# A change to a kernel

A Trainium2 kernel in raw Bass. Each change is traced through the code before it is run; then its result is given, and at the end why.

## The inputs

From the reference program:

~~~python
D_MODEL = 1024
BATCH = 1
SEQ = 512
DEPTH = 2
EXPAND = 2
D_INNER = EXPAND * D_MODEL
HEAD_DIM = 64
ROPE_THETA = 500000.0
ROPE_DIM = HEAD_DIM // 4
BLOCK = 128
EPS = 1e-6
DA_WIDTH = D_INNER // 2
DA_VDIM = 2 * HEAD_DIM
DA_HEADS = DA_WIDTH // DA_VDIM
HG_WIDTH = D_INNER - DA_WIDTH
HG_EXPAND = 128
HG_HEADS = HG_WIDTH // HG_EXPAND
HG_CHUNK = 64
SW_HEADS = D_INNER // HEAD_DIM
SW_KV_HEADS = SW_HEADS // 8
SW_WINDOW = 128
N_EVEN = (DEPTH + 1) // 2
N_ODD = DEPTH // 2
EVEN_SIZES = (DA_WIDTH, DA_WIDTH, DA_WIDTH, DA_WIDTH,
              HG_WIDTH, HG_WIDTH, HG_WIDTH, HG_WIDTH, HG_WIDTH)
ODD_SIZES = (D_INNER, SW_KV_HEADS * HEAD_DIM, SW_KV_HEADS * HEAD_DIM, D_INNER)
EVEN_IN = sum(EVEN_SIZES)
ODD_IN = sum(ODD_SIZES)
kernel_name = "hybrid_diffattn_hgrn2_swa_encoder"
_drawn_inputs = setup_inputs
def setup_inputs(seed: int = 0) -> dict:
    key = jax.random.key(seed)
    ks = jax.random.split(key, 16)
    f32 = jnp.float32
    nrm = lambda k, shp, sc: jax.random.normal(k, shp, f32) * sc
    return {
        "x": nrm(ks[0], (BATCH, SEQ, D_MODEL), 1.0),
        "norm_even": 1.0 + nrm(ks[1], (N_EVEN, D_MODEL), 0.02),
        "w_in_even": nrm(ks[2], (N_EVEN, D_MODEL, EVEN_IN), D_MODEL ** -0.5),
        "lambda_qk": nrm(ks[3], (N_EVEN, 4, HEAD_DIM), 0.1),
        "subln_w": 1.0 + nrm(ks[4], (N_EVEN, DA_VDIM), 0.02),
        "hgrn_norm_w": 1.0 + nrm(ks[5], (N_EVEN, HG_EXPAND), 0.02),
        "hgrn_lb_logits": nrm(ks[6], (2, N_EVEN, HG_WIDTH), 0.5),
        "w_out_even": nrm(ks[7], (N_EVEN, D_INNER, D_MODEL), D_INNER ** -0.5),
        "norm_odd": 1.0 + nrm(ks[8], (N_ODD, D_MODEL), 0.02),
        "w_in_odd": nrm(ks[9], (N_ODD, D_MODEL, ODD_IN), D_MODEL ** -0.5),
        "sink_logits": nrm(ks[10], (N_ODD, SW_HEADS), 0.5),
        "w_out_odd": nrm(ks[11], (N_ODD, D_INNER, D_MODEL), D_INNER ** -0.5),
        "final_norm": 1.0 + nrm(ks[12], (D_MODEL,), 0.02),
    }
def setup_inputs(seed=0):
    import zlib
    import numpy as np
    out = dict(_drawn_inputs(seed))
    spreads = {}
    factors = {'norm_even': 3.165,
     'lambda_qk': 8.0,
     'subln_w': 8.0,
     'hgrn_norm_w': 6.455,
     'norm_odd': 8.0,
     'sink_logits': 8.0,
     'final_norm': 2.893}
    for name, (base, spread) in spreads.items():
        noise = np.random.default_rng([zlib.crc32(name.encode()), seed]).standard_normal(out[name].shape)
        drawn = base * np.exp(spread * noise) if base else spread * noise
        out[name] = __import__('jax').numpy.asarray(drawn.astype(out[name].dtype))
    for name, factor in factors.items():
        out[name] = (out[name] * factor).astype(out[name].dtype)
    return out
~~~

## The kernel

This version passes the check below. Parts that the changes do not touch are left out, as marked.

~~~python
from contextlib import ExitStack
import numpy as np
import concourse.bass as bass
from concourse import mybir
ALU = mybir.AluOpType
ACT = mybir.ActivationFunctionType
AX_X = mybir.AxisListType.X
F32 = mybir.dt.float32
F32R = mybir.dt.float32r
BF16 = mybir.dt.bfloat16
U8 = mybir.dt.uint8
P = 128
SEQ = 512
DM = 1024
KT = DM // P
DI = 2 * DM
HD = 64
ROPE = HD // 4
NC = SEQ // P
HEADS = 8
PAIRS = 16
# ... lines 22 to 25 left out
SCALE = HD ** -0.5
LAM_INIT = 0.8 - 0.6 * 1.0
EPS = 1e-6
MASKED = -1e30
EXP_LOG = "natural_log_exp_and_others"
DMA = 16
SWAP = list(range(ROPE // 2, ROPE)) + list(range(ROPE // 2)) + list(range(ROPE, 32))
class Count:
    def __init__(self, sem, per=0, lead=0, unit=1):
        self.sem, self.per, self.lead, self.unit = sem, per, lead, unit
    def at(self, h, n):
        return self.unit * (self.lead + self.per * h + n)
    def due(self, h, n):
        return not isinstance(self.at(h, n), int) or self.at(h, n) > 0
# ... lines 40 to 47 stand in the diff
        return self.t[at]
def split_product(pe, out, hi, lo, moving_hi, moving_lo, start, stop):
    pe.matmul(out, hi, moving_hi, start=start, stop=False)
# ... lines 51 to 78 stand in the diff
    def __init__(self, nc, ctx, name, xT, w, scaled, rstd, hH, hL):
        sem = lambda s: Count(ctx.enter_context(nc.semaphore(f"{name}_{s}")))
        self.scaled_to, self.high, self.low = map(sem, ("scaled", "high", "low"))
        self.xT, self.w, self.scaled, self.rstd, self.hH, self.hL = xT, w, scaled, rstd, hH, hL
    def highs(self, act):
        for k in range(KT):
            act.wait_ge(self.scaled_to.sem, self.scaled_to.at(0, k + 1))
            act.activation(self.hH[:, k], self.scaled[:, k % 2], ACT.Copy).then_inc(self.high.sem, 1)
    def scale(self, dve):
        for k in range(KT + 1):
            if k < KT:
                if k >= 2:
                    dve.wait_ge(self.high.sem, self.high.at(0, k - 1))
                    dve.wait_ge(self.low.sem, self.low.at(0, k - 1))
                dve.scalar_tensor_tensor(out=self.scaled[:, k % 2], in0=self.xT[:, k], scalar=self.w[:, k:k + 1],
                                         in1=self.rstd, op0=ALU.mult, op1=ALU.mult).then_inc(self.scaled_to.sem, 1)
            if k >= 1:
                dve.wait_ge(self.high.sem, self.high.at(0, k))
                dve.tensor_tensor(self.hL[:, k - 1], self.scaled[:, (k - 1) % 2], self.hH[:, k - 1].bitcast(F32),
                                  ALU.subtract).then_inc(self.low.sem, 1)
    def project(self, pe, parts, banks):
        for k in range(KT):
            pe.wait_ge(self.low.sem, self.low.at(0, k + 1))
            for (w_hi, w_lo), bank in zip(parts, banks):
                mm = split_product(pe, bank[:], w_hi[:, k], w_lo[:, k], self.hH[:, k], self.hL[:, k],
# ... lines 104 to 115 stand in the diff
        parts = sb("parts", [P, 2, SEQ], F32R)
# ... lines 117 to 123 left out
        vt = sb("vt", [P, SEQ])
# ... lines 125 to 132 left out
        soft = sb("soft", [P, 2, SEQ])
        decay = sb("decay", [P, 2, SEQ])
        scaled = sb("scaled", [P, 2, 2, SEQ])
        attT = sb("attT", [P, 2560])
# ... lines 137 to 143 left out
        att = attT[:, 0:NC * SEQ].rearrange("p (s t) -> p s t", s=NC)
        att_diag = attT[:, :].rearrange("p (c w) -> p c w", w=SEQ + P)[:, :, 0:P]
# ... lines 146 to 152 stand in the diff
        x_landed = [sem(f"x_landed{i}", unit=DMA) for i in range(2)]
        landed = sem("constants_landed", unit=DMA)
# ... lines 155 to 157 left out
        ready = sem("constants_ready")
        lam_steps = sem("lambda_steps")
        w_in_sem = [sem(f"weights{i}_landed", 3, 1, unit=DMA) for i in range(3)]
        w_high, w_low = sem("weights_high", 9, 3), sem("weights_low", 9, 3)
# ... lines 162 to 165 left out
        summed = sem("decays_summed", 2 * NC)
# ... lines 167 to 171 left out
        squared = sem("squared", 2, -1)
        rooted = sem("rooted", 2, -1)
# ... lines 174 to 179 left out
        place_go = sem("place_go")
# ... lines 181 to 187 stand in the diff
        def bank_of(n):
            return PB[(n - 1) % 3], (n - 1) // 3 + 1
        def near(ap, l, first=0):
# ... lines 191 to 202 left out
        def final(h, first=HEADS - 1):
# ... lines 204 to 206 left out
        def out_bank(h, j):
            if final(h, HEADS):
                return (O, o_use(h, j // 2 + 2)) if j % 2 == 0 else (W, j // 2 + 1)
            if final(h) and j >= 4:
                return {4: (W, 3), 5: (PB[1], 3), 6: (W, 4), 7: (PB[2], 3)}[j]
# ... lines 212 to 218 stand in the diff
            sp.dma_start(eye[:], eye_d).then_inc(x_landed[0].sem, DMA)
            for i in range(2):
                for a in range(2):
                    part = x[2 * a * P:2 * (a + 1) * P, i * SEQ:(i + 1) * SEQ].rearrange("(t p) d -> p t d", p=P)
                    sp.dma_start(x_tiles[a][:, :, i * SEQ:(i + 1) * SEQ], part).then_inc(x_landed[i].sem, DMA)
# ... lines 224 to 227 left out
            def load(h, n):
                if w_low.due(h, n - 3):
                    sp.wait_ge(w_low.sem, w_low.at(h, n - 3))
                sp.sem_inc(load_go.sem, 1)
                head = h + 1 if n > 6 else h
                col = SECTION[(n - 1) % 9 + 1] * DM + head * P
                s = (n + 2) % 3
                sp.dma_start(w_raw[s][:], w_cols[:, :, bass.ds(col, P)]).then_inc(w_in_sem[s].sem, DMA)
# ... lines 236 to 242 stand in the diff
                sp.sem_inc(load_go.sem, 1)
                row = m * DM + h * P
                sp.dma_start(o_raw[:], w_out[bass.ds(row, P), :]).then_inc(o_in.sem, DMA)
# ... lines 246 to 253 left out
            def move_k(h):
                sp.wait_ge(roped.sem, roped.at(h, 10))
                for c in range(2):
                    for twice in range(2):
                        sp.dma_start(ks[HD * twice:HD * twice + HD, c, :, :].bitcast(F32),
                                     parts[HD * c:HD * c + HD, :, :].bitcast(F32)).then_inc(k_moved.sem, DMA)
# ... lines 260 to 265 left out
            def iteration(h, last):
# ... lines 267 to 276 left out
                if not last:
                    load(h, 12)
                    move_q(h)
                    move_k(h)
            iteration(0, False)
# ... lines 282 to 287 stand in the diff
            pe.sem_inc(W.full.sem, 1)
            for k in range(KT):
# ... lines 290 to 293 left out
                for t in range(NC):
                    mm = pe.transpose(S[k % 2][:, t * P:(t + 1) * P], x_tiles[t // 2][:, t % 2, k * P:(k + 1) * P],
# ... lines 296 to 302 stand in the diff
                    pe.wait_ge(w_low.sem, w_low.at(h, n))
# ... lines 304 to 456 left out
# ... lines 457 to 463 stand in the diff
            for k in range(0, KT, 2):
                act.wait_ge(x_turned.sem, x_turned.at(0, k + 1))
                act.activation(xT[:, k], S[0][:], ACT.Copy).then_inc(x_kept[0].sem, 1)
# ... lines 467 to 472 left out
            def high(h, n):
                s = (n + 2) % 3
                act.wait_ge(w_in_sem[s].sem, w_in_sem[s].at(h, (n + 2) // 3))
                bank, use = bank_of(n - 3)
                if bank.full.due(h, use):
                    act.wait_ge(bank.full.sem, bank.full.at(h, use))
                act.activation(w_hi[s][:], w_raw[s][:], ACT.Copy).then_inc(w_high.sem, 1)
# ... lines 480 to 503 left out
            def root(h, use, n):
                act.wait_ge(T.full.sem, T.full.at(h, use))
                if (y_da if n == 1 else y_hg).due(h, 0 if n == 1 else 1):
                    act.wait_ge((y_da if n == 1 else y_hg).sem, (y_da if n == 1 else y_hg).at(h, 0 if n == 1 else 1))
                act.activation(rstd[:], T[:], ACT.Ln, bias=eps, scale=1.0 / P).then_inc(T.free.sem, 1)
                act.wait_ge(T.free.sem, T.free.at(h, use))
                act.activation(rstd[:], rstd[:], ACT.Exp, scale=-0.5).then_inc(rooted.sem, 1)
# ... lines 511 to 521 left out
            def keep_values(h, use, into, out_use):
                act.wait_ge(T.full.sem, T.full.at(h, use))
                if O.full.due(h, out_use):
                    act.wait_ge(O.full.sem, O.full.at(h, out_use))
                act.activation(into[:, :, :].rearrange("p c f -> p (c f)"), T[:], ACT.Copy).then_inc(T.free.sem, 1)
# ... lines 527 to 531 left out
            def silu(h, n, into):
                bank, use = bank_of(n)
                act.wait_ge(bank.full.sem, bank.full.at(h, use))
                act.activation(into[:], bank[:], ACT.Silu).then_inc(bank.free.sem, 1)
# ... lines 536 to 579 left out
            def keep_vt(h, n, turned_use):
# ... lines 581 to 584 left out
                act.activation(vt[:], bank[:], ACT.Copy).then_inc(bank.free.sem, 1)
# ... lines 586 to 592 stand in the diff
            act.activation(lam_e, lam_e, ACT.Exp).then_inc(lam_steps.sem, 1)
            high(0, 1)
# ... lines 595 to 598 left out
            def iteration(h, first, last):
# ... lines 600 to 627 left out
                silu(h, 6, gate_a)
                act.preload_act_table_set(EXP_LOG)
# ... lines 630 to 636 stand in the diff
# ... lines 637 to 661 left out
            root(HEADS, 0, 1)
# ... lines 663 to 670 stand in the diff
            dve.sem_inc(W.free.sem, 1)
            for at, value in ((ones, 1.0), (eps, EPS), (gf[:, :, 0:1], 0.0), (gb[:, :, 0:1], 0.0)):
                dve.memset(at, value).then_inc(ready.sem, 1)
# ... lines 674 to 856 left out
            def low(h, n):
                s = (n + 2) % 3
                dve.wait_ge(w_high.sem, w_high.at(h, n))
                dve.tensor_tensor(w_lo[s][:], w_raw[s][:], w_hi[s][:].bitcast(F32),
                                  ALU.subtract).then_inc(w_low.sem, 1)
# ... lines 862 to 879 left out
            def iteration(h, first, last):
# ... lines 881 to 910 left out
# ... lines 911 to 917 stand in the diff
# ... lines 918 to 951 left out
# ... lines 952 to 966 stand in the diff
        o_hi, o_lo = sb("o_hi2", [P, 2, DM], F32R), sb("o_lo2", [P, 2, DM], F32R)
        y = sb("y2", [P, 2, 2, SEQ], F32R)
        parts = sb("parts2", [P, 2, SEQ], F32R)
# ... lines 970 to 974 left out
        summed = sb("summed", [P, SEQ])
        spread = sb("spread", [P, 2 * NC, HD])
        gate = sb("gate2", [P, 2, SEQ])
        gated = sb("gated", [P, 2, SEQ])
        vt = sb("vt2", [P, SEQ])
        turned = sb("turned2", [P, 2, SEQ])
        soft = sb("soft2", [P, 2, SEQ])
        small = sb("small2", [P, 64])
        sink, neg_sink = sb("sink", [P, 2 * PAIRS]), sb("neg_sink", [P, 2 * PAIRS])
        row_squares, row_rstd = sb("row_squares", [P, NC, 2]), sb("row_rstd", [P, NC])
        band_raw = sb("band_raw", [P, 2, P])
        band, eye_b = sb("band", [P, 2, P], BF16), sb("eye_b", [P, P], BF16)
        w_final = soft[:, :, :].rearrange("p a t -> p (a t)")
        rows = [w[:, :, :].rearrange("p k c -> p (k c)") for w in w_raw]
# ... lines 989 to 1012 stand in the diff
# ... lines 1013 to 1015 left out
        row_turned, row_squared, row_rooted = ([sem(f"pair{p}_rows_{what}") for p in range(2)]
# ... lines 1017 to 1023 stand in the diff
                 (1, 0): ((PB[0], 4), (T[0], 9)), (1, 1): ((T[1], 9), (PB[1], 3))}
        TWO = {(0, 0): (O, 4), (0, 2): (S[0], 9), (0, 4): (S[1], 9), (0, 6): (W, 11),
               (1, 0): (PB[0], 4), (1, 2): (T[0], 9), (1, 4): (T[1], 9), (1, 6): (PB[1], 3)}
# ... lines 1027 to 1033 stand in the diff
            lo, hi = max(0, t - 1), min(NC - 1, t + 1)
# ... lines 1035 to 1037 left out
        def turn_of(half, steady):
            return 5 * half + 1 if steady else 10
# ... lines 1040 to 1057 stand in the diff
                    sp.wait_ge(o_low.sem, o_low.at(h, m - 1))
                sp.sem_inc(load_go.sem, 1)
                row = m * DM + h * P
                sp.dma_start(o_raw[:, m], w_out[bass.ds(row, P), :]).then_inc(o_in[m].sem, DMA)
            def load_last(m):
                s, n = m, 3 + m
                sp.wait_ge(w_low.sem, w_low.at(HEADS - 1, n - SLOTS))
                row = m * DM + (HEADS - 1) * P
                sp.dma_start(w_raw[s][:, :, :].rearrange("p k c -> p (k c)"),
                             w_out[row:row + P, :]).then_inc(w_in_sem[s].sem, DMA)
            def move_q(h, half, roped_to):
                sp.wait_ge(roped.sem, roped.at(h, roped_to))
                for c in range(2):
                    for i in range(2):
                        sp.dma_start(qs[HD * i:HD * i + HD, half, c, :].bitcast(F32),
                                     parts[HD * c:HD * c + HD, i, :].bitcast(F32)).then_inc(q_moved.sem, DMA)
            def move_k(g, roped_to):
                sp.wait_ge(roped.sem, roped.at(0, roped_to))
                for c in range(2):
                    to = ks[:, (2 * g + c) * 2 * SEQ:(2 * g + c + 1) * 2 * SEQ].rearrange("p (i t) -> p i t", i=2)
# ... lines 1078 to 1088 stand in the diff
# ... lines 1089 to 1105 left out
            iteration(0, True, False)
# ... lines 1107 to 1114 stand in the diff
                    sp.wait_ge(kept.sem, kept.at(0, 2 * t + i + 1))
                    sp.dma_start(out[t * P:(t + 1) * P, i * SEQ:(i + 1) * SEQ],
                                 rows[t][:, i * SEQ:(i + 1) * SEQ]).then_inc(stores.sem, DMA)
            sp.wait_ge(stores.sem, stores.at(0, 2 * NC))
        @block.tensor
        def _(pe):
            def proj(h, n, first=0, end=KT):
                bank, use = bank_of(n)
                if first == 0:
                    if w_low.due(h, n):
# ... lines 1125 to 1131 stand in the diff
                if end == KT:
# ... lines 1133 to 1189 left out
            def turn_values(g):
                pe.wait_ge(PB[1].free.sem, PB[1].free.at(0, g - 2))
                if v_kept.due(0, g):
                    pe.wait_ge(v_kept.sem, v_kept.at(0, g))
# ... lines 1194 to 1200 stand in the diff
            proj(0, -1)
            turn_values(1)
            proj(0, 0)
            pe.wait_ge(ready.sem, ready.at(0, 3))
            pe.wait_ge(v_kept.sem, v_kept.at(0, 2))
            pe.wait_ge(k_moved.sem, k_moved.at(0, 8))
            def half_step(h, half, group, group_before, zeroth, last):
                n = 1 if half == 0 else 3
                before, h_before = 1 - half, (h if half else h - 1)
# ... lines 1210 to 1265 left out
                    mm.then_inc(bank.full.sem, 1)
            def add_first_part(j, bank):
                pe.wait_ge(y_low.sem, y_low.at(HEADS - 1, 1))
                pe.wait_ge(w_low.sem, w_low.at(HEADS - 1, 3))
                split_product(pe, bank[:], w_hi[0][:, j], w_lo[0][:, j], parts[:, 0], parts[:, 1],
                              False, True).then_inc(bank.full.sem, 1)
            def two_tiles(p, j):
                h, (bank, use) = HEADS - 1, TWO[p, j]
                pe.wait_ge(pair_low.sem, pair_low.at(0, p + 1))
                pe.wait_ge(w_low.sem, w_low.at(h, 4))
                pe.wait_ge(bank.free.sem, bank.free.at(h, use - 1))
                for i in range(2):
                    to = bank[:, pair(i)]
                    if j < 6:
                        split_product(pe, to, w_hi[0][:, j + i], w_lo[0][:, j + i], parts[:, 0, pair(p)],
                                      parts[:, 1, pair(p)], True, False)
                    mm = split_product(pe, to, w_hi[1][:, j + i], w_lo[1][:, j + i], y[:, 1, 0, pair(p)],
                                       y[:, 1, 1, pair(p)], j >= 6, True)
                mm.then_inc(bank.full.sem, 1)
            def last_values(t):
                lo, n = window(t)
                if t == 2:
                    pe.wait_ge(PB[1].free.sem, PB[1].free.at(HEADS - 1, 1))
# ... lines 1289 to 1359 left out
        @block.scalar
# ... lines 1361 to 1370 stand in the diff
                act.wait_ge(o_in[m].sem, o_in[m].at(h, 1))
                act.wait_ge(W.full.sem, W.full.at(h, 10))
                act.activation(o_hi[:, m], o_raw[:, m], ACT.Copy).then_inc(o_high.sem, 1)
            def soft_max(h, half, t):
                _, n = window(t)
# ... lines 1376 to 1397 left out
            def high_y(h, half):
                act.wait_ge(scaled_y.sem, scaled_y.at(h, half + 1))
                act.wait_ge(W.full.sem, W.full.at(h, 10))
                act.activation(y[:, half, 0], gated[:, half], ACT.Copy).then_inc(y_high.sem, 1)
            def exp_sink(h, half):
# ... lines 1403 to 1434 stand in the diff
                if not first:
                    high_turn(h_before, before, 3)
# ... lines 1437 to 1440 left out
                if half:
                    high(h, 4)
                    high(h, 5)
                soft_max(h, half, 0)
# ... lines 1445 to 1451 stand in the diff
                if not half:
                    high(h, 3)
# ... lines 1454 to 1532 left out
# ... lines 1533 to 1544 stand in the diff
# ... lines 1545 to 1547 left out
                dve.tensor_tensor(turned[:, 0], bank[:], rope[:, 0], ALU.mult).then_inc(roped.sem, 1)
# ... lines 1549 to 1579 left out
            def keep_values(g):
                dve.wait_ge(v_high.sem, v_high.at(0, g + 1))
                dve.tensor_tensor(v[:, :, 2 * g:2 * g + 2, 1], T[0][:].rearrange("p (c e f) -> p c e f", e=2, f=HD),
                                  v[:, :, 2 * g:2 * g + 2, 0].bitcast(F32), ALU.subtract).then_inc(v_kept.sem, 1)
# ... lines 1584 to 1616 left out
            def add_out(h, js, use):
                for j in js:
                    dve.wait_ge(W.full.sem, W.full.at(h, use))
                    dve.wait_ge(W.free.sem, W.free.at(h, use - 1))
# ... lines 1621 to 1627 stand in the diff
            def low_out(h, m):
# ... lines 1629 to 1644 stand in the diff
                out = lambda j: zeroth or add_out(h, [4 * half + j], 5 * half + 2 + j)
                if not first:
# ... lines 1647 to 1670 left out
# ... lines 1671 to 1676 stand in the diff
# ... lines 1677 to 1679 left out
                if last:
                    low(h, 4)
                elif not half:
# ... lines 1683 to 1688 stand in the diff
# ... lines 1689 to 1804 left out
def hybrid_encoder(nc, x, norm_even, w_in_even, lambda_qk, subln_w, hgrn_norm_w, w_out_even, norm_odd, w_in_odd,
                   sink_logits, w_out_odd, final_norm, rope_d, levels_d, eye_d, band_d, out):
    with ExitStack() as ctx:
        sb = lambda name, shape, dt=F32: ctx.enter_context(nc.sbuf_tensor(name, shape, dt))
        xT = sb("xT", [P, KT, SEQ])
        eye, ones, eps = sb("eye", [P, P]), sb("ones", [P, P]), sb("eps", [P, 1])
        rope = sb("rope", [P, 2, SEQ])
# ... lines 1812 to 1823 stand in the diff
    ang = np.arange(SEQ, dtype=f32)[None, :] * inv[:, None].astype(f32)
    cos, sin = np.cos(ang).astype(f32), np.sin(ang).astype(f32)
    rope = np.zeros((P, 2, SEQ), f32)
# ... lines 1827 to 1836 left out
    band = np.stack([np.where(k >= q, 0.0, MASKED), np.where(k <= q, 0.0, MASKED)], 1).astype(f32)
# ... lines 1838 to 1862 left out
~~~

## The check

Each version is built for the chip and then run in the instruction-level simulator with its race detector on. The run must end, and the outputs must be finite and agree with the reference within bounds. A version can fail by a data race, a semaphore race, a deadlock, NaN or inf, wrong values, a read of memory that it has not written, or a refusal by the build. The simulator fills memory that was never written with NaN and refuses most reads of bytes that still belong to an earlier tile. The race detector takes semaphore waits and drains, with what follows from them, as order. Queue order serves between TensorE's matmuls and transposes, except in the row-tile case below; on another engine it does not order a compute instruction's write after an earlier compute instruction's read, whatever the distance. It also counts as data races, when nothing orders them, two engines on one PSUM bank and 32-partition quadrant, reads included; two matmuls from different row tiles of one tiling mode into one bank and quadrant; and two Pool instructions in which different Q7 cores both read or both write the same 16 partitions, the cores being counted from each operand's start partition. A wait on an engine's compute instruction covers its earlier compute instructions. Most reads of SBUF or PSUM bytes last written under another tensor's name are refused, padding included.

## Change 1, to the kernel above

~~~diff
--- before.py
+++ after.py
@@ -40,8 +40,8 @@
 def chunked(ap, width=P):
     return ap.rearrange("p (c w) -> p c w", w=width)
 class Bank:
-    def __init__(self, nc, ctx, name, per=0, lead=0):
-        self.t = ctx.enter_context(nc.psum_tensor(f"bank_{name}", [P, SEQ], F32))
+    def __init__(self, nc, ctx, name, per=0, lead=0, tensor=None):
+        self.t = ctx.enter_context(nc.psum_tensor(f"bank_{name}", [P, SEQ], F32)) if tensor is None else tensor
         self.full = Count(ctx.enter_context(nc.semaphore(f"{name}_full")), per, lead)
         self.free = Count(ctx.enter_context(nc.semaphore(f"{name}_free")), per, lead)
     def __getitem__(self, at):
@@ -51,28 +51,30 @@
     pe.matmul(out, hi, moving_lo, start=False, stop=False)
     return pe.matmul(out, lo, moving_hi, start=False, stop=stop)
 class Root:
-    def __init__(self, nc, ctx, name, xT, ones, eps, squares, rstd, bank):
+    def __init__(self, nc, ctx, name, xT, ones, eps, squares, rstd):
         sem = lambda s: Count(ctx.enter_context(nc.semaphore(f"{name}_{s}")))
         self.squared, self.added, self.summed = map(sem, ("squared", "added", "summed"))
         self.logged, self.rooted = map(sem, ("logged", "rooted"))
-        self.xT, self.ones, self.eps, self.squares, self.rstd, self.bank = xT, ones, eps, squares, rstd, bank
+        self.xT, self.ones, self.eps, self.squares, self.rstd = xT, ones, eps, squares, rstd
     def square(self, act, k):
-        if k >= 4:
-            act.wait_ge(self.added.sem, self.added.at(0, max(1, k - 4)))
-        act.activation(self.squares[k % 4], self.xT[:, k], ACT.Square).then_inc(self.squared.sem, 1)
+        slots = len(self.squares)
+        if k >= slots:
+            act.wait_ge(self.added.sem, self.added.at(0, max(1, k - slots)))
+        act.activation(self.squares[k % slots], self.xT[:, k], ACT.Square).then_inc(self.squared.sem, 1)
     def add(self, dve, k):
         dve.wait_ge(self.squared.sem, self.squared.at(0, k + 1))
         if k == 1:
             dve.tensor_tensor(self.rstd, self.squares[0], self.squares[1], ALU.add).then_inc(self.added.sem, 1)
         else:
             dve.wait_ge(self.added.sem, self.added.at(0, k - 1))
-            dve.tensor_tensor(self.rstd, self.rstd, self.squares[k % 4], ALU.add).then_inc(self.added.sem, 1)
-    def sum(self, pe):
+            dve.tensor_tensor(self.rstd, self.rstd, self.squares[k % len(self.squares)],
+                              ALU.add).then_inc(self.added.sem, 1)
+    def sum(self, pe, bank):
         pe.wait_ge(self.added.sem, self.added.at(0, KT - 1))
-        pe.matmul(self.bank[:], self.ones, self.rstd, start=True, stop=True).then_inc(self.summed.sem, 1)
-    def root(self, act):
+        pe.matmul(bank[:], self.ones, self.rstd, start=True, stop=True).then_inc(self.summed.sem, 1)
+    def root(self, act, bank):
         act.wait_ge(self.summed.sem, self.summed.at(0, 1))
-        act.activation(self.rstd, self.bank[:], ACT.Ln, bias=self.eps, scale=1.0 / DM).then_inc(self.logged.sem, 1)
+        act.activation(self.rstd, bank[:], ACT.Ln, bias=self.eps, scale=1.0 / DM).then_inc(self.logged.sem, 1)
         act.wait_ge(self.logged.sem, self.logged.at(0, 1))
         act.activation(self.rstd, self.rstd, ACT.Exp, scale=-0.5).then_inc(self.rooted.sem, 1)
 class Scale:
@@ -104,12 +106,41 @@
                                    k == 0, k == KT - 1)
                 if k == KT - 1:
                     mm.then_inc(bank.full.sem, 1)
+class Unscaled:
+    def __init__(self, nc, ctx, name, xT, w, hH, hL):
+        sem = lambda s: Count(ctx.enter_context(nc.semaphore(f"{name}_{s}")))
+        self.high, self.low = map(sem, ("high", "low"))
+        self.xT, self.w, self.hH, self.hL = xT, w, hH, hL
+    def split_high(self, act, k):
+        act.activation(self.hH[:, k], self.xT[:, k], ACT.Copy, scale=self.w[:, k:k + 1]).then_inc(self.high.sem, 1)
+    def split_low(self, dve, k):
+        dve.wait_ge(self.high.sem, self.high.at(0, k + 1))
+        dve.scalar_tensor_tensor(out=self.hL[:, k], in0=self.xT[:, k], scalar=self.w[:, k:k + 1],
+                                 in1=self.hH[:, k].bitcast(F32), op0=ALU.mult,
+                                 op1=ALU.subtract).then_inc(self.low.sem, 1)
+class Handover:
+    def __init__(self, nc, ctx, xT, wn, ones, eps, rstd):
+        self.hH = ctx.enter_context(nc.sbuf_tensor("hH", [P, KT, SEQ], F32R))
+        self.hL = ctx.enter_context(nc.sbuf_tensor("hL", [P, KT, SEQ], F32R))
+        tensors = [ctx.enter_context(nc.psum_tensor(f"bank_proj{b}", [P, SEQ], F32)) for b in range(2)]
+        self.tensors = tensors
+        self.PB = [Bank(nc, ctx, f"odd_proj{b}", 2, 2 + b, tensors[b]) for b in range(2)]
+        self.raw = Unscaled(nc, ctx, "unscaled", xT, wn[:, 1], self.hH, self.hL)
+        self.rms = Root(nc, ctx, "rms_next", xT, ones, eps, None, rstd)
+        self.w_landed = [Count(ctx.enter_context(nc.semaphore(f"odd_weights{i}_landed")), 1,
+                               (1, 1, 2, 1)[i], DMA) for i in range(4)]
+    def project(self, pe, w_hi, w_lo, bank, tiles):
+        for k in tiles:
+            pe.wait_ge(self.raw.low.sem, self.raw.low.at(0, k + 1))
+            mm = split_product(pe, bank[:], w_hi[:, k], w_lo[:, k], self.hH[:, k], self.hL[:, k], k == 0, k == KT - 1)
+            if k == KT - 1:
+                mm.then_inc(bank.full.sem, 1)
 def even_layer(nc, w_raw, w_hi, w_lo, wn, rstd, xT, eye, ones, rope, eps, x, w_in, w_out, norm, lam, subln, hgw,
-               rope_d, levels_d, eye_d, w_in_next, norm_next):
+               rope_d, levels_d, eye_d, w_in_next, norm_next, over):
     with ExitStack() as ctx:
         sb = lambda name, shape, dt=F32: ctx.enter_context(nc.sbuf_tensor(name, shape, dt))
         sem = lambda name, *a, **k: Count(ctx.enter_context(nc.semaphore(name)), *a, **k)
-        hH, hL = sb("hH", [P, KT, SEQ], F32R), sb("hL", [P, KT, SEQ], F32R)
+        hH, hL = over.hH, over.hL
         o_raw = sb("o_raw", [P, DM])
         o_hi, o_lo = sb("o_hi", [P, 2, DM], F32R), sb("o_lo", [P, 2, DM], F32R)
         y = sb("y", [P, 2, 2, SEQ], F32R)
@@ -146,7 +177,7 @@
         key_sum = attT[:, NC * SEQ:2560]
         mask_raw = scaled[:, :, :, :].rearrange("p a b t -> p (a b t)")[:, 0:LEVELS * P].rearrange(
             "p (l t) -> p l t", t=P)
-        PB = [Bank(nc, ctx, f"proj{b}", 3, 1) for b in range(3)]
+        PB = [Bank(nc, ctx, f"proj{b}", 3, 1, (*over.tensors, None)[b]) for b in range(3)]
         S = [Bank(nc, ctx, "score0", 10, 0), Bank(nc, ctx, "score1", 9, 0)]
         O, W = Bank(nc, ctx, "out", 6, -4), Bank(nc, ctx, "wide", 4, -3)
         T = Bank(nc, ctx, "turn", 8, 0)
@@ -181,7 +212,8 @@
         load_go = sem("load_go")
         near_exp, near_scaled = sem("near_decays", LEVELS), sem("near_scaled", LEVELS)
         squares = (turned[:, 0], turned[:, 1], decay[:, 0], decay[:, 1])
-        rms, rms_next = (Root(nc, ctx, name, xT, ones, eps, squares, rstd[:], T) for name in ("rms", "rms_next"))
+        rms, rms_next = Root(nc, ctx, "rms", xT, ones, eps, squares, rstd[:]), over.rms
+        rms_next.squares = [chunked(attT[:, 0:4 * SEQ], SEQ)[:, i] for i in range(4)] + list(squares)
         nrm = Scale(nc, ctx, "norm_even", xT, wn[:, 0], soft, rstd[:], hH, hL)
         w_cols, w_next = (w.rearrange("(k p) n -> p k n", p=P) for w in (w_in, w_in_next))
         SECTION = {1: 5, 2: 6, 3: 7, 4: 4, 5: 8, 6: 3, 7: 0, 8: 1, 9: 2}
@@ -212,7 +244,7 @@
             return (W, j // 2 + 1) if j % 2 == 0 else (O, j // 2 + 2)
         last_hi = ks[:, :, :, :].rearrange("p c i t -> p (c i t)").rearrange("p (m d) -> p m d", m=2)
         last_lo = [tile[:, :, :].rearrange("p i t -> p (i t)") for tile in (qs, parts)]
-        last_y = hH[:, 0:2]
+        last_y = w_hi[2][:, :, :].rearrange("p k c -> p (k c)").rearrange("p (i t) -> p i t", i=2)
         block = ctx.enter_context(nc.Block())
         @block.sync
         def _(sp):
@@ -236,7 +268,12 @@
             def load_next(n):
                 sp.wait_ge(w_low.sem, w_low.at(HEADS - 1, n - 3))
                 s, col = n - 7, ODD_FIRST[n - 7]
-                sp.dma_start(w_raw[s][:], w_next[:, :, col:col + P]).then_inc(w_in_sem[s].sem, DMA)
+                count = over.w_landed[s] if n == 9 else w_in_sem[s]
+                sp.dma_start(w_raw[s][:], w_next[:, :, col:col + P]).then_inc(count.sem, DMA)
+            def load_odd(i):
+                sp.wait_ge(w_low.sem, w_low.at(HEADS - 1, 7 + i))
+                col = (DI + 3 * P, 0)[i]
+                sp.dma_start(w_raw[i][:], w_next[:, :, col:col + P]).then_inc(over.w_landed[i].sem, DMA)
             def load_out(h, m):
                 if o_low.due(h, m):
                     sp.wait_ge(o_low.sem, o_low.at(h, m))
@@ -282,6 +319,8 @@
             with sp.Fori(1, HEADS - 1) as h:
                 iteration(h, False)
             iteration(HEADS - 1, True)
+            for i in range(2):
+                load_odd(i)
         @block.tensor
         def _(pe):
             pe.sem_inc(O.full.sem, 1)
@@ -296,7 +335,7 @@
                                       eye[:])
                 mm.then_inc(x_turned.sem, 1)
             pe.wait_ge(ready.sem, ready.at(0, 4))
-            rms.sum(pe)
+            rms.sum(pe, T)
             def proj(h, n, first=0, end=KT):
                 bank, use = bank_of(n)
                 if first == 0:
@@ -457,7 +496,8 @@
             sum_squares(HEADS, 0, 1)
             out_tiles(HEADS - 1, [6, 7])
             out_tiles(HEADS, range(8))
-            rms_next.sum(pe)
+            over.project(pe, w_hi[0], w_lo[0], over.PB[0], range(KT))
+            over.project(pe, w_hi[1], w_lo[1], over.PB[1], range(2))
         @block.scalar
         def _(act):
             act.preload_act_table_set(EXP_LOG)
@@ -586,7 +626,7 @@
             high(0, -2)
             high(0, -1)
             act.wait_ge(ready.sem, ready.at(0, 4))
-            rms.root(act)
+            rms.root(act, T)
             nrm.highs(act)
             high(0, 0)
             act.wait_ge(lam_steps.sem, lam_steps.at(0, 2))
@@ -630,7 +670,8 @@
                 if not last:
                     keep_mix(h, 3)
                 high_out(h, 0)
-                high(h, 9)
+                if not last:
+                    high(h, 9)
                 square(h, 6, 2)
                 keep_far(h, 1)
                 near_decays(h, 0)
@@ -663,8 +704,8 @@
             for j in range(KT):
                 bank, use = out_bank(HEADS, j)
                 act.wait_ge(bank.free.sem, bank.free.at(HEADS, use))
+                over.raw.split_high(act, j)
                 rms_next.square(act, j)
-            rms_next.root(act)
         @block.vector
         def _(dve):
             dve.sem_inc(O.free.sem, 1)
@@ -911,7 +952,8 @@
                 near_differences(h, 0)
                 near_differences(h, 1)
                 low_out(h, 0)
-                low(h, 9)
+                if not last:
+                    low(h, 9)
                 near_scale(h, 0)
                 near_differences(h, 2)
                 near_scale(h, 1)
@@ -952,15 +994,17 @@
             add_out(HEADS - 1, [6, 7])
             for j in range(KT):
                 add_out(HEADS, [j])
-                if j >= 2:
-                    rms_next.add(dve, j - 1)
-            rms_next.add(dve, KT - 1)
-def odd_layer(nc, w_raw, w_hi, w_lo, wn, rstd, xT, eye, ones, rope, eps, w_in, w_out, norm_out, sink_d, band_d, out):
+                if j >= 1:
+                    over.raw.split_low(dve, j - 1)
+            over.raw.split_low(dve, KT - 1)
+            for j in range(1, KT):
+                rms_next.add(dve, j)
+def odd_layer(nc, w_raw, w_hi, w_lo, rstd, xT, eye, rope, eps, w_in, w_out, norm_out, sink_d, band_d, out, over):
     with ExitStack() as ctx:
         sb = lambda name, shape, dt=F32: ctx.enter_context(nc.sbuf_tensor(name, shape, dt))
         sem = lambda name, *a, **k: Count(ctx.enter_context(nc.semaphore(name)), *a, **k)
         SLOTS = 4
-        hH, hL = sb("hH2", [P, KT, SEQ], F32R), sb("hL2", [P, KT, SEQ], F32R)
+        hH, hL = over.hH, over.hL
         w_raw = w_raw + [sb("w_raw3", [P, KT, P])]
         w_hi, w_lo = w_hi + [sb("w_hi3", [P, KT, P], F32R)], w_lo + [sb("w_lo3", [P, KT, P], F32R)]
         o_raw = sb("o_raw2", [P, 2, DM])
@@ -989,24 +1033,26 @@
         swapped = vt[:].rearrange("p (t q) -> p t q", q=P)
         row_max, neg_max = small[:, 0:16], small[:, 16:32]
         row_sum, weight = small[:, 32:48], small[:, 48:64]
-        PB = [Bank(nc, ctx, f"odd_proj{b}", 2, 3) for b in range(2)]
+        PB = over.PB
         S = [Bank(nc, ctx, f"odd_score{a}", 8) for a in range(2)]
-        T = [Bank(nc, ctx, f"odd_turn{a}", 8) for a in range(2)]
+        T = [Bank(nc, ctx, f"odd_turn{a}", 8, a) for a in range(2)]
         O, W = Bank(nc, ctx, "odd_out", 4), Bank(nc, ctx, "odd_wide", 10, -9)
         ready, landed = sem("odd_constants_ready"), sem("odd_constants_landed", unit=DMA)
-        w_in_sem = [sem(f"odd_weights{i}_landed", 1, (1, 1, 0, 1)[i], unit=DMA) for i in range(SLOTS)]
+        w_in_sem = over.w_landed
         load_go = sem("odd_load_go")
-        w_high, w_low = sem("odd_weights_high", 4, 3), sem("odd_weights_low", 4, 3)
+        w_high, w_low = sem("odd_weights_high", 4, 4), sem("odd_weights_low", 4, 4)
         o_in = [sem(f"odd_out_weights{m}_landed", 1, 0, unit=DMA) for m in range(2)]
         o_high, o_low = sem("odd_out_weights_high", 2), sem("odd_out_weights_low", 2)
         peak, neg_peak = sem("odd_row_max", 16), sem("odd_neg_row_max", 8)
         roped = sem("odd_roped", 10, 15)
         k_moved, q_moved = sem("odd_k_moved", unit=DMA), sem("odd_q_moved", 8, 4, unit=DMA)
         v_turned, v_kept = sem("odd_v_turned"), sem("odd_v_kept")
+        rope_scaled = sem("rope_scaled")
         sink_shift, sink_exp = sem("sink_shifted", 2), sem("sink_exp", 2)
         weighed = sem("weighed", 4)
         probs_high = [sem(f"turned_probs_high{a}", 8) for a in range(2)]
         swap, added = sem("halves_swapped", 8), sem("halves_added", 4)
+        opened = sem("gate_opened", 2)
         spread_out = sem("weights_spread", 2)
         scaled_y, y_high, y_low = sem("odd_y_scaled", 2), sem("odd_y_high", 2), sem("odd_y_low", 2)
         v_high = sem("values_high")
@@ -1017,7 +1063,6 @@
                                                for what in ("turned", "squared", "rooted"))
         kept = sem("rows_kept")
         final_landed, stores = sem("final_norm_landed", unit=DMA), sem("stored", unit=DMA)
-        nrm = Scale(nc, ctx, "norm_odd", xT, wn[:, 1], soft, rstd[:], hH, hL)
         ROWS = {(0, 0): (S[0], 10), (1, 0): (S[1], 10), (0, 1): (W, 12), (1, 1): (O, 5),
                 (2, 0): (T[0], 10), (3, 0): (PB[0], 5), (2, 1): (T[1], 10), (3, 1): (PB[1], 4)}
         ADDED = {(0, 0): ((O, 4), (S[0], 9)), (0, 1): ((S[1], 9), (W, 11)),
@@ -1027,7 +1072,11 @@
         pair = lambda p: slice(2 * P * p, 2 * P * (p + 1))
         w_cols = w_in.rearrange("(k p) n -> p k n", p=P)
         def bank_of(n):
-            return PB[(n - 1) % 2], (n - 1) // 2 + 1
+            if n == -5:
+                return PB[0], -1
+            return (T[1], 0) if n == -3 else (PB[(n - 1) % 2], (n - 1) // 2 + 1)
+        def slot(n):
+            return (n + 5) % 3 if n <= 0 else (n + 2) % SLOTS
         def key_head(h, half):
             return 2 * half + h // 4
         def window(t):
@@ -1040,18 +1089,16 @@
         block = ctx.enter_context(nc.Block())
         @block.sync
         def _(sp):
-            sp.dma_start(sink[:], sink_d.broadcast_to([P, 2 * PAIRS])).then_inc(landed.sem, DMA)
-            sp.dma_start(band_raw[:], band_d).then_inc(landed.sem, DMA)
             def load(h, n):
-                if w_low.due(h, n - SLOTS):
-                    sp.wait_ge(w_low.sem, w_low.at(h, n - SLOTS))
+                if n != 1:
+                    sp.wait_ge(w_low.sem, w_low.at(h, n - (SLOTS if n > 0 else 3)))
                 sp.sem_inc(load_go.sem, 1)
                 gates = DI + 4 * P
-                if n <= 0:
-                    col = {-2: DI + 3 * P, -1: 0, 0: gates}[n]
+                if n == 0:
+                    col = gates
                 else:
                     col = (KT * P, gates + KT * P, P, gates + P)[(n - 1) % 4] + (h + (n - 1) // 4) * P
-                s = (n + 5) % SLOTS
+                s = slot(n)
                 sp.dma_start(w_raw[s][:], w_cols[:, :, bass.ds(col, P)]).then_inc(w_in_sem[s].sem, DMA)
             def load_out(h, m):
                 if o_low.due(h, m - 1):
@@ -1078,11 +1125,12 @@
                     for i in range(2):
                         sp.dma_start(to[HD * i:HD * i + HD].bitcast(F32),
                                      parts[HD * c:HD * c + HD, :, :].bitcast(F32)).then_inc(k_moved.sem, DMA)
-            for n in range(-2, 1):
-                load(0, n)
             load(0, 1)
+            load(0, 0)
+            sp.dma_start(sink[:], sink_d.broadcast_to([P, 2 * PAIRS])).then_inc(landed.sem, DMA)
+            sp.dma_start(band_raw[:], band_d).then_inc(landed.sem, DMA)
+            move_k(0, -10)
             load(0, 2)
-            move_k(0, -10)
             move_k(1, -5)
             move_q(0, 0, 0)
             def iteration(h, zeroth, last):
@@ -1107,8 +1155,6 @@
             with sp.Fori(1, HEADS - 1) as h:
                 iteration(h, False, False)
             iteration(HEADS - 1, False, True)
-            sp.wait_ge(nrm.high.sem, nrm.high.at(0, KT))
-            sp.wait_ge(nrm.low.sem, nrm.low.at(0, KT))
             sp.dma_start(w_final, norm_out.broadcast_to([P, DM])).then_inc(final_landed.sem, DMA)
             for t in range(NC):
                 for i in range(2):
@@ -1125,7 +1171,7 @@
                         pe.wait_ge(w_low.sem, w_low.at(h, n))
                     if bank.free.due(h, use - 1):
                         pe.wait_ge(bank.free.sem, bank.free.at(h, use - 1))
-                s = (n + 5) % SLOTS
+                s = slot(n)
                 for k in range(first, end):
                     mm = split_product(pe, bank[:], w_hi[s][:, k], w_lo[s][:, k], hH[:, k], hL[:, k],
                                        k == 0, k == KT - 1)
@@ -1194,7 +1240,9 @@
                 for c in range(NC):
                     mm = pe.transpose(T[0][:, c * P:(c + 1) * P], vt[:, c * P:(c + 1) * P], eye[:])
                 mm.then_inc(v_turned.sem, 1)
-            nrm.project(pe, [(w_hi[s], w_lo[s]) for s in range(2)], PB)
+            over.project(pe, w_hi[1], w_lo[1], PB[1], range(2, 4))
+            over.rms.sum(pe, O)
+            over.project(pe, w_hi[1], w_lo[1], PB[1], range(4, KT))
             proj(0, -3)
             turn_values(0)
             proj(0, -2)
@@ -1361,10 +1409,10 @@
         def _(act):
             act.preload_act_table_set(EXP_LOG)
             def high(h, n):
-                s = (n + 5) % SLOTS
-                act.wait_ge(w_in_sem[s].sem, w_in_sem[s].at(h, (n + 3) // SLOTS))
-                bank, use = bank_of(n - SLOTS)
-                if bank.full.due(h, use):
+                s = slot(n)
+                act.wait_ge(w_in_sem[s].sem, w_in_sem[s].at(h, (n + 2) // SLOTS))
+                if n not in (-3, 1):
+                    bank, use = bank_of(n - (SLOTS if n > 1 else 3))
                     act.wait_ge(bank.full.sem, bank.full.at(h, use))
                 act.activation(w_hi[s][:], w_raw[s][:], ACT.Copy).then_inc(w_high.sem, 1)
             def high_out(h, m):
@@ -1403,32 +1451,24 @@
                 act.wait_ge(sink_shift.sem, sink_shift.at(h, half + 1))
                 at = weight[:, 8 * half:8 * half + 8]
                 act.activation(at, at, ACT.Exp).then_inc(sink_exp.sem, 1)
-            def silu(h, n, half, zeroth=False):
+            def silu(h, n, half):
                 bank, use = bank_of(n)
-                act.wait_ge(bank.full.sem, bank.full.at(h, use))
-                if n == 2 and not zeroth:
-                    act.wait_ge(W.free.sem, W.free.at(h, turn_of(0, True)))
-                act.activation(gate[:, half], bank[:], ACT.Silu).then_inc(bank.free.sem, 1)
-            nrm.highs(act)
-            high(0, -2)
-            high(0, -1)
-            def take_values(g):
-                act.wait_ge(PB[1].full.sem, PB[1].full.at(0, g - 2))
-                if v_turned.due(0, g):
-                    act.wait_ge(v_turned.sem, v_turned.at(0, g))
-                act.activation(vt[:], PB[1][:], ACT.Copy).then_inc(PB[1].free.sem, 1)
+                act.wait_ge(bank.free.sem, bank.free.at(h, use))
+                act.activation(gate[:, half], gate[:, half], ACT.Silu).then_inc(opened.sem, 1)
             def keep_values(g):
                 act.wait_ge(v_turned.sem, v_turned.at(0, g + 1))
                 act.activation(v[:, :, 2 * g:2 * g + 2, 0], T[0][:].rearrange("p (c e f) -> p c e f", e=2, f=HD),
                                ACT.Copy).then_inc(v_high.sem, 1)
-            take_values(0)
+            high(0, -3)
+            over.rms.root(act, O)
+            high(0, -2)
+            high(0, -1)
             high(0, 0)
+            keep_values(0)
             high(0, 1)
-            keep_values(0)
-            take_values(1)
             high(0, 2)
             keep_values(1)
-            silu(0, 0, 0, True)
+            silu(0, 0, 0)
             def half_step(h, half, zeroth, last):
                 before, h_before = 1 - half, (h if half else h - 1)
                 first, outs = zeroth and not half, not zeroth and not half
@@ -1445,7 +1485,7 @@
                 if not first:
                     spread_weight(h_before, before)
                     swap_halves(h_before, before, 1)
-                    silu(h_before, 4 - 2 * half, half, zeroth)
+                    silu(h_before, 4 - 2 * half, half)
                 high_turn(h, half, 0)
                 act.preload_act_table_set(EXP_LOG)
                 soft_max(h, half, 1)
@@ -1533,12 +1573,22 @@
             root_rows(1)
         @block.vector
         def _(dve):
-            nrm.scale(dve)
-            dve.wait_ge(landed.sem, landed.at(0, 2))
-            dve.tensor_scalar(neg_sink[:], sink[:], -1.0, None, ALU.mult).then_inc(ready.sem, 1)
-            dve.tensor_copy(band[:], band_raw[:]).then_inc(ready.sem, 1)
-            dve.tensor_copy(eye_b[:], eye[:]).then_inc(ready.sem, 1)
-            dve.wait_ge(ready.sem, ready.at(0, 3))
+            def scale_rope():
+                dve.wait_ge(over.rms.rooted.sem, over.rms.rooted.at(0, 1))
+                for i in range(2):
+                    dve.tensor_tensor(rope[:, i], rope[:, i], rstd[:], ALU.mult).then_inc(rope_scaled.sem, 1)
+                dve.wait_ge(rope_scaled.sem, rope_scaled.at(0, 2))
+            def take_values(g):
+                dve.wait_ge(PB[1].full.sem, PB[1].full.at(0, g - 2))
+                if v_turned.due(0, g):
+                    dve.wait_ge(v_turned.sem, v_turned.at(0, g))
+                dve.tensor_tensor(vt[:], PB[1][:], rstd[:], ALU.mult).then_inc(PB[1].free.sem, 1)
+            def scale_gate(h, n, half, weight_use=None):
+                bank, use = bank_of(n)
+                dve.wait_ge(bank.full.sem, bank.full.at(h, use))
+                if weight_use is not None:
+                    dve.wait_ge(W.free.sem, W.free.at(h, weight_use))
+                dve.tensor_tensor(gate[:, half], bank[:], rstd[:], ALU.mult).then_inc(bank.free.sem, 1)
             def rotate(h, n):
                 bank, use = bank_of(n)
                 i = {-5: -15, -3: -10, -1: -5, 1: 0, 3: 5}[n]
@@ -1621,7 +1671,7 @@
                     dve.tensor_tensor(xT[:, j], xT[:, j], W[:], ALU.add).then_inc(W.free.sem, 1)
                     use += 1
             def low(h, n):
-                s = (n + 5) % SLOTS
+                s = slot(n)
                 dve.wait_ge(w_high.sem, w_high.at(h, n))
                 dve.tensor_tensor(w_lo[s][:], w_raw[s][:], w_hi[s][:].bitcast(F32),
                                   ALU.subtract).then_inc(w_low.sem, 1)
@@ -1629,16 +1679,26 @@
                 dve.wait_ge(o_high.sem, o_high.at(h, m + 1))
                 dve.tensor_tensor(o_lo[:, m], o_raw[:, m], o_hi[:, m].bitcast(F32),
                                   ALU.subtract).then_inc(o_low.sem, 1)
+            low(0, -3)
+            scale_rope()
+            rotate(0, -5)
             low(0, -2)
-            rotate(0, -5)
+            take_values(0)
             low(0, -1)
+            dve.wait_ge(landed.sem, landed.at(0, 2))
+            dve.tensor_scalar(neg_sink[:], sink[:], -1.0, None, ALU.mult).then_inc(ready.sem, 1)
+            dve.tensor_copy(band[:], band_raw[:]).then_inc(ready.sem, 1)
+            dve.tensor_copy(eye_b[:], eye[:]).then_inc(ready.sem, 1)
+            dve.wait_ge(ready.sem, ready.at(0, 3))
+            low(0, 0)
             rotate(0, -3)
-            low(0, 0)
+            keep_values(0)
             low(0, 1)
-            keep_values(0)
+            take_values(1)
+            low(0, 2)
             rotate(0, -1)
             keep_values(1)
-            low(0, 2)
+            scale_gate(0, 0, 0)
             def half_step(h, half, zeroth, last):
                 before, h_before = 1 - half, (h if half else h - 1)
                 first, use = zeroth and not half, turn_of(half, not zeroth)
@@ -1671,6 +1731,8 @@
                 out(0)
                 if last:
                     low(h, 3)
+                if not zeroth:
+                    scale_gate(h, 2 * half + 2, 1 - half, use)
                 add_halves(h, half, 0)
                 out(1)
                 maxima(h, half, 3)
@@ -1683,6 +1745,8 @@
                     low(h, 3)
                 else:
                     low(h, 6)
+                if zeroth:
+                    scale_gate(h, 2 * half + 2, 1 - half, None if first else use)
                 out(3)
             def iteration(h, zeroth, last):
                 half_step(h, 0, zeroth, last)
@@ -1812,12 +1876,12 @@
         rstd, wn = sb("rstd", [P, SEQ]), sb("wn", [P, 2, KT])
         w_raw = [sb(f"w_raw{i}", [P, KT, P]) for i in range(3)]
         w_hi, w_lo = ([sb(f"w_{part}{i}", [P, KT, P], F32R) for i in range(3)] for part in ("hi", "lo"))
+        over = Handover(nc, ctx, xT, wn, ones[:], eps[:], rstd[:])
         even_layer(nc, w_raw, w_hi, w_lo, wn, rstd, xT, eye, ones[:], rope, eps[:], x, w_in_even,
                    w_out_even, norm_even, lambda_qk, subln_w,
-                   hgrn_norm_w, rope_d, levels_d, eye_d, w_in_odd, norm_odd)
-        odd_layer(nc, w_raw, w_hi, w_lo, wn, rstd, xT, eye, ones[:], rope, eps[:], w_in_odd,
-                  w_out_odd, final_norm, sink_logits,
-                  band_d, out)
+                   hgrn_norm_w, rope_d, levels_d, eye_d, w_in_odd, norm_odd, over)
+        odd_layer(nc, w_raw, w_hi, w_lo, rstd, xT, eye, rope, eps[:], w_in_odd, w_out_odd, final_norm, sink_logits,
+                  band_d, out, over)
 def constants():
     f32 = np.float32
     inv = f32(500000.0) ** (-np.arange(0, ROPE, 2, dtype=f32) / f32(ROPE))
~~~

### Trace

1. The hunks, in order.
 - `Bank` takes an optional tensor.
 - `Root` takes its bank at the call and allows any number of square slots.
 - `Unscaled` and `Handover` are new: hH, hL, two PSUM banks and the semaphores shared by both layers.
 - Even layer: PB[0..1] sit on the handover tensors, `rms_next` gets 8 square slots, `last_y` moves from hH to w_hi[2], weight 9 is not split in the last head, `load_odd` is new, and PE projects PB[0] fully and two tiles of PB[1].
 - Odd layer: slots, leads, T[1] lead 1, load order, rope scaled by rstd, values and gates scaled on DVE, SiLU in place with `opened`.

2. Does hH/hL get overwritten while still needed? `split_high` for j runs after ACT waits `bank.free.at(HEADS, use)`, an increment that DVE makes after PE's output tile. PE starts and completes matmuls in order, so the last head's projections have ended. `last_y` was in hH[:, 0:2], which the split would have destroyed; it is now w_hi[2], 8*128 = 1024 elements as 2 x 512, still F32R. Slot 2 held n=6 ((6+2)%3=2), already projected, and `if not last: high(h, 9)` keeps weight 9 out of it. Odd `high(0, -3)` rewrites w_hi[2] only after ACT has passed every `bank.free` of the last tiles. Closed.

3. Are PB[0] and PB[1] free for the early projection? Its first matmul waits `raw.low` >= 1. DVE posts that after its add of tile 0 and after `high` >= 1 from ACT. A wait on a compute instruction covers earlier compute instructions of its engine, so old reads of both banks are covered, and so are w_lo[0] and w_lo[1] from `low(7, 7)` and `low(7, 8)`. PB[1] continues in the odd layer with k == 0 only once; the sum into O is another bank, and the Trainium skill's PSUM page says `first_mm` clears only its own bank. Closed.

4. Squares: slots 0..3 lie in attT[:, 0:2048], slots 4..7 in turned and decay. With 8 slots and KT=8 no square reuses a slot. Adds k=2..7 each wait the preceding `added`; `sum` waits 7. ACT's Ln waits `summed`, its Exp waits `logged`. O is used again by PE only after the wait on `k_moved` 8, which follows `roped`, which follows `rooted`. Closed.

5. Landing counts. w_landed leads are (1,1,2,1).
 - n=-3, slot 2: (-1)//4=-1, so 1 load.
 - n=-2, slot 0: 1. n=-1, slot 1: 1. n=0, slot 2: 2.
 - n=1, slot 3: 1. n=2, slot 0: 2. n=5, slot 3: 2. n=6, slot 0: 3.
 `load_next(9)` gives slot 2 its first load and `load(0, 0)` its second, after w_low 4-3=1. `load_odd` waits w_low 3+63+7=73 and 74; the last head ends at exactly 74 without n=9. These match.

6. Bank counts. PB[0] lead 2: n=-5 full 1, n=-1 full 2, n=1 full 3. PB[1] lead 3: n=-4 full 1, n=-2 full 2, n=0 full 3, n=2 full 4. T[1] lead 1: n=-3 full 1; its predecessor is 0, so nothing is waited for. `high` at n=-2, -1, 0, 2, 3 asks PB[0] 1, PB[1] 1, T[1] 1, PB[1] 2, PB[0] 2, each being the last reader of that slot.

7. Can the start-up block itself? SP issues load 1, load 0 (w_low 1), sink and band, move_k 0 (roped 5), then load 2 (w_low 2). DVE does low -3, rope, rotate -5, low -2, take 0, low -1, then waits for the constants, whose DMAs precede load 2 and need only roped 5. ACT's root needs PE's sum, which needs adds already made. ACT high 0 needs PE's n=-3, which needs w_low 1. ACT keep 0 needs turn 0, which needs take 0. DVE low 1 needs ACT high 1, after keep 0. DVE low 2 needs load 2, issued after rotate -5. PE n=0 needs w_low 4 and PB[1].free 2. DVE ends with `scale_gate(0, 0, 0)`, and ACT's SiLU waits PB[1].free 3. No cycle appears.

8. Is every projection scaled once? q and k go through rope[:, i], multiplied by rstd over tokens; values through vt*rstd; gates through bank*rstd. The norm weight is in hH + hL: `x*w - hH`. Rope is not used unscaled afterwards in the printed lines. Each DVE instruction has one PSUM input. The low part takes the product's rounding in fp32, small against the check.

9. `opened` is never waited on in the printed lines; does the reader of gate see SiLU done? ACT's `silu(h, 2, 1)` runs in half-step (h, 1), while the tile is gated in the next half-step, along with W. The old wait on `W.free` at `turn_of` before SiLU indicates that the gating reads W. That W is made by PE after ACT's `spread_weight` of the next half-step, later on ACT than this SiLU. A wait on `W.full` would carry the order; the gating lines are left out.

10. Does `scale_gate` overwrite a gate still being read by DVE? Queue order does not serve there. It waits `W.free.at(h, use)`, with use 1 or 6 in a steady head and 10 in the zeroth head's second half; that increment is on the gating read. Only the start-up call `scale_gate(0, 0, 0)` and the zeroth first half skip it, where gate[:, 0] and gate[:, 1] have no earlier reader. Closed on those lines.

11. Could `scale_gate(7, 4, 0)` wait for a projection that the last head lacks? The `last` branches contain both `low(h, 3)` and `low(h, 4)` without testing half, so the last flag fits only half 0, where n=2 exists. `last_values` then waits PB[1].free at (7, 1), which this call gives. Whether PE issues n=2 before needing DVE's later maxima lies in omitted lines; the later placement in the zeroth half suits a later projection there.

12. The removed waits on nrm.high and nrm.low guarded `soft`, which only `Scale` used in the printed odd layer, so w_final has no other writer. SBUF growth is nil, since hH and hL only move. Removed semaphores roughly balance the new ones.

13. No fault follows from the printed lines. The riskiest access is the in-place SiLU on gate against its DVE reader, ordered by the next half-step's weights in W; second is DVE's earlier wait for the gate's projection. The forecast is that the version passes.

Verdict before the run: it passes the check (chance of passing: 77 in 100).

### Result

The version failed with a data race.

~~~text
RaceCondition: Single-core race (core 0)
WRITE(w_raw0) without proper synchronization with prior op READ(w_raw0) which is Activation instruction #961, but this WRITE is only synchronized with Activation instructions through #958. The current op is SDMA packets on HWDGE queue of SP (qSPDynamicHW) engines 0,1,2,3,4,5,6,7,8,9,10,11,12,13,14,15 (#284 on engine 0).
Prior Instruction I-6550 : ACT Activation wait:S[odd_proj1_full]>=R[Activation_tmp_6532] out=[dt.float32r@w_hi0_set:[[1024, 128], [1, 1024]]] in=[dt.float32@w_raw0_set:[[1024, 128], [1, 1024]], 0, 1, 0] func=ActivationFunctionType.Copy  update:S[odd_weights_high]++1
Current Instruction I-3888 :  SP DMACopy wait:S[odd_weights_low]>=31 out=[dt.float32@w_raw0_set:[[1024, 128], [1, 1024]]] in=[dt.float32@in_w_out_odd_set+917504:[[1024, 128], [1, 1024]]] queue=qSPDynamicHW mode=Copy oob_is_err=True cce_op=AluOpType.bypass single_packet=False ant_dge_precooked=True  update:S[odd_weights0_landed]+=16
~~~

## Trying a fix

The DMA in the message waits `odd_weights_low` >= 31 and writes w_raw0 from w_out offset 917504 = 7*128*1024: this is `load_last(0)`, with `w_low.at(7, -1)` = 4+28-1 = 31. The unordered reader is ACT's copy of w_raw0 to w_hi0 behind `odd_proj1_full`: `high(6, 6)`, which is head 7's n=2, and whose low part counts 34. The new `slot(n)` puts n=2 in slot 0, n=3 in 1 and n=4 in 2; `load_last` kept the old slots 0 and 1. The same slip stands in `add_first_part` and `two_tiles`, while `high(7, 3)` and any `high(7, 4)` read slots 1 and 2. A repair must move load and readers together. Waiting for 34 instead would leave the landing counts and the split on other slots.

~~~diff
--- before.py
+++ after.py
@@ -1108,5 +1108,5 @@
                 sp.dma_start(o_raw[:, m], w_out[bass.ds(row, P), :]).then_inc(o_in[m].sem, DMA)
             def load_last(m):
-                s, n = m, 3 + m
+                s, n = slot(3 + m), 3 + m
                 sp.wait_ge(w_low.sem, w_low.at(HEADS - 1, n - SLOTS))
                 row = m * DM + (HEADS - 1) * P
@@ -1316,5 +1316,5 @@
                 pe.wait_ge(y_low.sem, y_low.at(HEADS - 1, 1))
                 pe.wait_ge(w_low.sem, w_low.at(HEADS - 1, 3))
-                split_product(pe, bank[:], w_hi[0][:, j], w_lo[0][:, j], parts[:, 0], parts[:, 1],
+                split_product(pe, bank[:], w_hi[1][:, j], w_lo[1][:, j], parts[:, 0], parts[:, 1],
                               False, True).then_inc(bank.full.sem, 1)
             def two_tiles(p, j):
@@ -1326,7 +1326,7 @@
                     to = bank[:, pair(i)]
                     if j < 6:
-                        split_product(pe, to, w_hi[0][:, j + i], w_lo[0][:, j + i], parts[:, 0, pair(p)],
+                        split_product(pe, to, w_hi[1][:, j + i], w_lo[1][:, j + i], parts[:, 0, pair(p)],
                                       parts[:, 1, pair(p)], True, False)
-                    mm = split_product(pe, to, w_hi[1][:, j + i], w_lo[1][:, j + i], y[:, 1, 0, pair(p)],
+                    mm = split_product(pe, to, w_hi[2][:, j + i], w_lo[2][:, j + i], y[:, 1, 0, pair(p)],
                                        y[:, 1, 1, pair(p)], j >= 6, True)
                 mm.then_inc(bank.full.sem, 1)
~~~

The two loads now wait 31 and 32, the low splits that last read slots 1 and 2. Landing counts agree: slot 1 reaches 9 loads and slot 2 reaches 10, as `high` asks. Nothing is added to space or semaphores. The risk is a left-out line of the tail that still names w_hi[0] or w_hi[1], or a second fault around the gates that the race hid, since their SiLU and projection order rest on left-out lines. A pass is more likely than not. Chance of passing: 77 in 100.

The patched version passed the check.

The pass confirms that moving the loads and PE's reads to slots 1 and 2 together is enough; the patched version was not run on a chip. The patch cures the fault and adds no wait, and the change keeps all it set out to do. No hunk was tested alone, so the run does not show what PE's new indices do without the moved loads, or the reverse. The printed lines show no further place to mend.

## Why change 1 failed

A DMA may overwrite a slot only behind a wait that covers the last split read from that same slot. The rule comes from the code and the check's message. Before the change `w_low.at(7, -1)` was 3+28-1 = 30 and covered head 6's n=3, which lay in slot 0, the slot that `load_last(0)` wrote.

A chip would be harmed: nothing keeps the DMA behind ACT's read. Beyond that (not run), slot 2's n=4 would wait for a tenth landing of only nine.

The trace in hindsight. No step visited `load_last`. Step 5 recounted the landings of n=-3 to 2, 5 and 6 under the new map but left out n=3 and n=4, the last head's included, so the hard-coded `s, n = m, 3 + m` went unseen. Counting on, slot 1's ninth landing for n=3 would come from `load_last(1)`, and slot 2's tenth from nowhere.

Step 11 quoted `low(h, 3)` and `low(h, 4)` for the last head without working out their slots.

Step 7 says that the DMAs of the constants need `roped` 5. They do not: SP issues both before `move_k(0, -10)`, the first wait on `roped`, so they stand only behind `load(0, 0)` and its wait for `w_low` 1. That slip did not decide the result.

Step 13 was false: `load_last` stands in the printed lines and shows the fault, and the access that raced was its write of `w_raw[0]`, not the gate.

To carry over. When a change replaces a slot formula, list every use of those buffers, hard-coded indices in unchanged lines included, and work out the new slot, its previous tenant and the wait value for each, through the last iteration's special loads.
